# A change to a kernel

A Trainium2 kernel in raw Bass. Each change is traced through the code before it is run; then its result is given, and at the end why.

## The inputs

From the reference program:

~~~python
D_MODEL = 1024
BATCH = 1
SEQ = 256
DEPTH = 4
CHUNK = 64
N_MIXERS = 3
EPS = 1e-6
D_FF = 4 * D_MODEL
MEM_LEN = 256
X_HEADS = 4
X_HEAD_DIM = 256
X_WIDTH = X_HEADS * X_HEAD_DIM
SSM_D_INNER = 2 * D_MODEL
SSM_HEAD_DIM = 64
SSM_HEADS = SSM_D_INNER // SSM_HEAD_DIM
SSM_GROUPS = 8
SSM_HPG = SSM_HEADS // SSM_GROUPS
SSM_STATE = 128
SSM_CONV = 4
SSM_BC = SSM_GROUPS * SSM_STATE
SSM_CONV_DIM = SSM_D_INNER + 2 * SSM_BC
SSM_IN = SSM_D_INNER + SSM_CONV_DIM + SSM_HEADS + X_WIDTH
DIFF_HEADS = 8
DIFF_HEAD_DIM = 64
DIFF_V_DIM = 2 * DIFF_HEAD_DIM
DIFF_QK = DIFF_HEADS * 2 * DIFF_HEAD_DIM
DIFF_WIDTH = DIFF_HEADS * DIFF_V_DIM
DIFF_IN = 2 * DIFF_QK + DIFF_WIDTH + X_WIDTH
Q_BLOCK = 128
SGU_BLOCK = 128
SGU_GROUPS = 8
SGU_WIDTH = D_MODEL
SGU_GROUP_DIM = SGU_WIDTH // SGU_GROUPS
SGU_IN = 2 * SGU_WIDTH + X_WIDTH
N_SSM = (DEPTH + 2) // 3
N_DIFF = (DEPTH + 1) // 3
N_SGU = DEPTH // 3
kernel_name = 'hybrid_streaming_encoder_trunk'
~~~

The reference program's inputs, by name, type and shape:

~~~text
x: float32 [1, 256, 1024]
mem: float32 [1, 256, 1024]
norm_mix: float32 [4, 1024]
norm_ffn: float32 [4, 1024]
mem_norm: float32 [1024]
w_mem_kv: float32 [4, 1024, 2048]
xq_norm: float32 [4, 256]
xk_norm: float32 [4, 256]
w_ff1: float32 [4, 1024, 4096]
w_ff2: float32 [4, 4096, 1024]
w_in_ssm: float32 [2, 1024, 7200]
ssm_conv_w: float32 [2, 4, 4096]
ssm_conv_b: float32 [2, 4096]
ssm_dt_bias: float32 [2, 32]
ssm_a_log: float32 [2, 32]
ssm_d: float32 [2, 32]
ssm_gate_norm: float32 [2, 2048]
w_out_ssm: float32 [2, 3072, 1024]
w_in_diff: float32 [1, 1024, 4096]
diff_q_norm: float32 [1, 64]
diff_k_norm: float32 [1, 64]
diff_lq1: float32 [1, 64]
diff_lk1: float32 [1, 64]
diff_lq2: float32 [1, 64]
diff_lk2: float32 [1, 64]
diff_sub_norm: float32 [1, 128]
w_out_diff: float32 [1, 2048, 1024]
w_in_sgu: float32 [1, 1024, 3072]
sgu_v_norm: float32 [1, 1024]
sgu_w_s: float32 [1, 8, 128, 128]
sgu_b_s: float32 [1, 8, 128]
w_out_sgu: float32 [1, 2048, 1024]
~~~

## The kernel

This version passes the check below. Parts that the changes do not touch are left out, as marked.

~~~python
import math
from contextlib import ExitStack
import numpy as np
import concourse.bass as bass
from concourse import mybir
F32 = mybir.dt.float32
F32R = mybir.dt.float32r
I32 = mybir.dt.int32
ALU = mybir.AluOpType
ACT = mybir.ActivationFunctionType
AX = mybir.AxisListType
P = 128
D, SEQ, DEPTH, DFF = 1024, 256, 4, 4096
MEM = 256
TT = SEQ // P
XH, XD = 4, 256
DIN, SH, SG, SHD, SN, TAPS = 2048, 32, 8, 64, 128, 4
HPG = SH // SG
GW = DIN // SG
BC = SG * SN
XBC = DIN + 2 * BC
DH, DHD = 8, 64
SGG, SGW = 8, 128
EPS = 1e-6
COLS = 512
UK = 2
UNIT = UK * COLS
RING = 4
AHEAD = 4
KIND = [i % 3 for i in range(DEPTH)]
SSM, DIFF, SGU = 0, 1, 2
MIXT = {SSM: DIN // P, DIFF: D // P, SGU: D // P}
CROSS0 = 16
LAMBDA_INIT = 0.8 - 0.6 * math.exp(-0.3 * 1)
RSQRT_SEED = float(0x5F3759DF)
PC = {}
_n = 0
for _name, _w in (("norm_mix", DEPTH * 8), ("norm_ffn", DEPTH * 8), ("mem_norm", 8), ("xq", DEPTH * 2), ("xk", DEPTH * 2),
                  ("conv_w", 2 * TAPS * 32), ("conv_b", 2 * 32), ("gate", 2 * 16), ("dq", 1), ("dk", 1), ("dsub", 1), ("b_s", 8)):
    PC[_name] = _n
    _n += _w
NPC = _n
RW = {"dt_bias": 0, "a_log": 64, "ssm_d": 128, "lq1": 192, "lk1": 256, "lq2": 320, "lk2": 384}
NRW = 448
CN = {"ident": 0, "upto": 128, "after": 256, "dist": 384, "sgu_mask": 384 + 384}
NCN = CN["sgu_mask"] + 128
COST = {
    "turn": (0.85, 0.9, 0.45), "nt_turn": (0.85, 0, 0.45), "norm_sq": (1.9, 0, 0), "norm_red": (0, 1.2, 0), "norm_r": (0, 0, 0), "norm_mul": (0, 1.45, 0),
    "evac": (1.2, 0, 0), "conv": (1.0, 2.7, 0), "silu": (1.1, 0, 0), "xs_turn": (1.2, 0, 0.9), "dt": (0, 0.4, 0), "dt_turn": (0.3, 0.7, 0.2),
    "dt_soft": (0, 0.8, 0), "decay": (0.3, 0, 0.4), "ssd_mv": (0, 0, 0), "ssd_xd": (0, 0, 0), "ssd_a": (1.5, 0.6, 0.55), "ssd_m": (0, 1.8, 0), "ssd_b": (0.4, 0.85, 2.15),
    "ssd_o": (0, 1.7, 0.43), "yg_square": (1.2, 0, 0), "group_scale": (0.8, 0, 0), "d_score": (0, 2.6, 1.3), "d_exp": (2.0, 0, 0), "d_norm": (0, 1.9, 0),
    "d_turn": (0.5, 0, 0.34), "d_av": (1.2, 0, 0.64), "o_scale": (0, 1.4, 0), "x_score": (0, 0.7, 1.72), "x_exp": (1.3, 0, 0), "x_norm": (0, 0.9, 0),
    "x_turn": (0.6, 0, 0.45), "x_out": (0.6, 0.7, 1.72), "relu2": (1.3, 2.6, 0), "ff_split": (1.06, 1.23, 0), "ssq": (1.5, 0, 0), "xn": (0, 1.5, 0),
    "x_add": (0, 1.5, 0), "sgu_sq": (1.2, 0, 0), "sgu_red": (0, 1.2, 0), "sgu_scale": (0, 1.0, 0), "sgu_mix": (0, 1.0, 0.86), "sgu_mask": (0, 1.2, 0),
}
LATE = 2.0
class Job:
    def __init__(self, plan, banks, act, dve):
        self.banks, self.readers = banks, (act, dve)
        self.done = self.act = self.dve = 0
        self.before = []
        for b in banks:
            old = plan.last.get(b)
            if old is not None and old not in self.before:
                assert old.is_read(), (b, len(plan.steps))
                self.before.append(old)
            plan.last[b] = self
    def is_read(self):
        return self.done and (self.act or not self.readers[0]) and (self.dve or not self.readers[1])
    def finish(self, plan):
        plan.n_jobs += 1
        self.done = plan.n_jobs
    def read_act(self, plan):
        if self.readers[0]:
            plan.n_act += 1
            self.act = plan.n_act
    def read_dve(self, plan):
        if self.readers[1]:
            plan.n_dve += 1
            self.dve = plan.n_dve
class Plan:
    def __init__(self):
        self.steps, self.units, self.release = [], [], []
        self.n_jobs = self.n_act = self.n_dve = self.n_used = 0
        self.last, self.pair, self.misc = {}, 1, (4, 5, 6, 7)
        self.misc_at = 0
        self.threads, self.parts, self.n = [], {}, {}
        self.shared = False
        self.low_later = self.ticks = 0
        self.norm_ahead = False
        self.load, self.lo_on, self.lo_n, self.n_lo = [0.0, 0.0], [], [], [0, 0]
        self.build()
    def count(self, what):
        self.n[what] = self.n.get(what, 0) + 1
        return self.n[what]
    def step(self, kind, **kw):
        kw["kind"] = kind
        kw.setdefault("w", len(self.units))
        kw["low_later"] = self.low_later
        self.steps.append(kw)
        self.n[kind, "placed"] = self.n.get((kind, "placed"), 0) + 1
        a, d, p = COST.get(kind, (0, 0, 0))
        self.work(a, d, p)
        return kw
    def in_order(self, kind, n):
        while self.n.get((kind, "placed"), 0) < n:
            yield 1
    def work(self, act, dve, pe):
        for e, c in enumerate((act, dve)):
            self.load[e] = max(self.load[e] + c - pe, 0.0)
    def stream_job(self, act, dve):
        self.pair ^= 1
        banks = (2 * self.pair, 2 * self.pair + 1)
        self.until(lambda: all(b not in self.last or self.last[b].is_read() for b in banks))
        return Job(self, banks, act, dve)
    def misc_job(self, act, dve, read=True):
        for _ in range(len(self.misc)):
            self.misc_at += 1
            bank = self.misc[self.misc_at % len(self.misc)]
            if bank not in self.last or self.last[bank].is_read():
                break
        job = Job(self, (bank,), act, dve)
        job.finish(self)
        if read:
            job.read_act(self)
            job.read_dve(self)
        return job
    def spawn(self, thread, delay=0):
        entry = [delay, thread, len(self.units), None]
        self.threads.append(entry)
        if delay == 0:
            self.advance(entry)
        return entry
    def is_late(self, kind):
        if kind is None:
            return False
        return any(c and self.load[e] > LATE for e, c in enumerate(COST[kind][:2]))
    def advance(self, entry, early=False):
        while entry[0] <= 0 and (early or not self.is_late(entry[3])):
            try:
                said = next(entry[1])
            except StopIteration:
                self.threads.remove(entry)
                return
            entry[0], entry[3] = said if isinstance(said, tuple) else (said, None)
    def turned(self, *keys):
        return all(k in self.ready and (len(self.units) > self.ready_at[k][0] or self.ticks > self.ready_at[k][1]) for k in keys)
    def tick(self, early=False):
        self.ticks += 1
        for entry in list(self.threads):
            if early or entry[2] < len(self.units):
                entry[0] -= 1
                self.advance(entry, early)
    def until(self, there):
        for _ in range(100):
            if there():
                return
            self.tick(early=True)
        assert False
    def low_part_on(self, u):
        return 1
# ... lines 162 to 180 left out
    def block(self, form, src, weight, col, job, then):
        for n in range(4):
            self.unit(form, src, (weight, n * UK, col), job, n == 0, n == 3, self.parts[src][n], ((2 * n, 2 * n + 1),) * 2,
                      then=then if n == 3 else None)
    def evac(self, job, evac, **kw):
        job.read_act(self)
        job.read_dve(self)
        return self.step("evac", job=job, evac=evac, **kw)
    def turn(self, src, m, dst, hi, lo, gain, ready):
        job = self.misc_job(True, True)
        self.step("turn", src=src, m=m, dst=dst, hi=hi, lo=lo, gain=gain, ready=ready, job=job)
        return job
    def sum_squares(self, src, nb, x_dve=0):
        self.step("ssq", src=src, nb=nb, n=self.count("ssq"), x_dve=x_dve, rms=self.n.get("rms", 0), rms_ffn=self.n.get("rms_ffn", 0))
    def rms(self, what):
        n = self.count("rms")
        self.step("rms", what=what, n=n, ssq=self.n["ssq"])
        return n
    def rms_ffn(self):
        n = self.count("rms_ffn")
        self.step("rms_ffn", n=n, ssq=self.n["ssq"])
# ... lines 202 to 228 left out
    def normed(self, src, weight, col, groups, r, dst, n, gain):
        job = self.stream_job(True, True)
        self.block("nat", src, weight, col, job, lambda: self.row_norm(job, groups, r, dst, 4 * n, gain))
    def plain(self, form, src, weight, col, evac, **kw):
        job = self.stream_job(True, False)
        self.block(form, src, weight, col, job, lambda: self.evac(job, evac, **kw))
        return job
    def key(self, i, n):
        self.normed("mem", ("w_mem_kv", i), n * COLS, 2, ("m", self.r_m), "kT", n, ("xk", i))
    def value(self, i, n):
        if not self.units:
            job = self.v_act[n] = self.stream_job(True, False)
            def later():
                yield 2
                self.evac(job, "v", nb=n, r=("m", self.r_m))
            self.block("nat", "mem", ("w_mem_kv", i), (2 + n) * COLS, job, lambda: self.spawn(later()))
            return
        self.v_act[n] = self.plain("nat", "mem", ("w_mem_kv", i), (2 + n) * COLS, "v", nb=n, r=("m", self.r_m))
    def query(self, i, weight, col, n, r):
        self.normed("hT", weight, col + n * COLS, 2, r, "qT", n, ("xq", i))
# ... lines 249 to 274 left out
    def cross(self, i, spacing):
        for h in range(XH):
            while not self.turned(("kT", h // 2), ("qT", h // 2)):
                yield 1
            self.spawn(self.head(i, h))
            yield spacing
# ... lines 281 to 318 left out
    def x_norm(self, i):
        self.misc = (4, 5, 6, 7)
        for nb in range(2):
            self.sum_squares("x", nb, self.x_halves[nb])
        r = self.rms("x")
        n = self.count("xn")
        yield 2
        self.step("xn", n=n, rms=r)
        yield 2
        yield from self.x_turns(i, n)
    def x_turns(self, i, n):
        for m in range(4):
            self.parts["hT"].append(self.turn("xn", m, "hT", (2 * m, 2 * m + 1), (2 * m, 2 * m + 1), ("norm_mix", 8 * i + 2 * m), ("xn_new", n)))
            if m % 2:
                yield 1
    def accumulators(self):
        a = Job(self, (2 * self.pair ^ 2, (2 * self.pair ^ 2) + 1), False, True)
        b = Job(self, (2 * self.pair, 2 * self.pair + 1), False, True)
        return a, b
# ... lines 338 to 340 left out
        def added(job, nb):
            job.read_dve(self)
            self.step("x_add", job=job, nb=nb, r=r)
        def first_turns():
            if what == "turn":
                self.parts["hT"] = []
                for m in range(2):
                    self.parts["hT"].append(self.turn("x", m, "hT", (2 * m, 2 * m + 1), (2 * m, 2 * m + 1), (gain[0], gain[1] + 2 * m),
                                                      ("dve_free", a.dve)))
# ... lines 350 to 383 left out
        def unit(n, job, nb, last, then):
            key, tile, at = order[n]
            self.until(lambda: key in self.parts)
            self.unit("nat", "act", (name, tile, nb * COLS), job, n == 0, last, self.parts[key], at, then=then)
# ... lines 388 to 401 left out
        def relu2(job, b):
            nf = self.count("ff")
            job.read_act(self)
            job.read_dve(self)
            self.step("relu2", job=job, nf=nf, b=b)
            def rest():
                yield 1
                self.step("ff_split", nf=nf, b=b)
            self.spawn(rest())
        def up(b):
            job = Job(self, up_banks[b > 0], True, True)
            self.block("wide", "hT", ("w_ff1", i), b * COLS, job, lambda: relu2(job, b))
        def unit(b, k, job, nb, last, then):
            t0 = (4 * b + k) % 24
            self.unit("nat", "act", (("w_ff2", i), 4 * b + k, nb * COLS), job, b == 0 and k == 0, last, None, ((t0, t0 + 1),) * 2,
                      nf=i * nblk + b + 1, then=then)
        def down(b):
            if b == 0:
                acc.extend((Job(self, a_banks, False, True), Job(self, (6, 7), False, True)))
            for k in (0, 2):
                for nb in range(2):
                    unit(b, k, acc[nb], nb, False, None)
# ... lines 424 to 469 left out
        def conv_block(ft):
            job = self.stream_job(True, True)
            def taps():
                if 0 < ft < 16:
                    self.until(lambda: ft // 4 - 1 in xs_act)
                self.step("conv", l=l, ft=ft, half=0, job=job, n=self.count("conv"))
                self.spawn(silu(job, ft))
            self.block("feat", "hT", w, DIN + ft * P, job, taps)
        def rows(g):
            while self.decay_act is None:
                yield 1
            self.step("ssd_r", g=g, l=l, n=l * SG + g)
            ready["r", g] = True
        def gaps(g):
            while ("r", g) not in ready:
                yield 1
            self.step("ssd_gap", g=g, l=l, n=l * SG + g, decay=self.decay_act)
            ready["gap", g] = True
        def weighted(g):
            while g // 2 not in xs_act or ("gap", g) not in ready or (g and ("xd", g - 1) not in ready):
                yield 1
            self.step("ssd_xd", g=g, l=l, n=l * SG + g, xs=xs_act[g // 2], done_y=ready["y", g - 2] if g > 1 else 0)
            ready["xd", g] = True
# ... lines 493 to 527 left out
        def square(g):
            n = l * SG + g
            self.step("yg_square", g=g, n=n)
            if g in (3, 5, 7):
                self.spawn(group_norm({3: (0, 1, 2, 3), 5: (4, 5), 7: (6, 7)}[g]), 1)
            yield 1
        def group_norm(gs):
            n = self.count("gn")
            self.step("group_r", what=SSM, n=n, first=gs[0] * TT, count=len(gs) * TT, squares=("yg_sq", l * SG + gs[-1] + 1))
            yield 2, "group_scale"
            for g in gs:
                k = self.count("mix")
                self.step("group_scale", g=g, gn=n)
                yield 1, "turn"
                self.parts["mix", g] = self.turn("mix", g, "act", (g, 8 + g), (g, 8 + g), ("gate", 16 * l + 2 * g), ("mix_new", k))
# ... lines 543 to 567 left out
    def dt_chain(self, i, l, job):
        job.read_dve(self)
        self.step("dt", job=job)
        yield 1
        tj = self.misc_job(False, True)
        self.step("dt_turn", l=l, n=l + 1, dtT=job.dve, job=tj)
        yield 1
        self.step("dt_soft", l=l, n=l + 1, expa=self.n["expa"])
        yield 8
        job = self.misc_job(True, False)
        self.step("decay", n=l + 1, job=job)
        self.decay_act = job.act
    def diff(self, i, l):
# ... lines 581 to 583 left out
        def lam():
            self.step("lam", n=self.count("expa"))
            yield 0
        self.spawn(lam(), 3)
        def one(h):
# ... lines 589 to 608 left out
            if h % 4 == 3:
                self.spawn(o_norm(h // 4), 9 if h == 3 else 1)
        def heads():
            for h in range(DH):
                while not self.turned(("dq", h // 4), ("dk", h // 4)) or h // 4 not in dv_act:
                    yield 1
                self.spawn(one(h))
                yield 4
        def o_norm(half):
            n = self.count("gn")
            self.step("group_r", what=DIFF, n=n, first=8 * half, count=8, squares=("act_free", o_act[4 * half + 3]))
            yield 2, "o_scale"
            k = self.count("mix")
            self.step("o_scale", half=half, gn=n)
            for m in range(2 * half, 2 * half + 2):
                yield 1, "turn"
                self.parts["mix", m] = self.turn("mix", m, "act", (2 * m, 2 * m + 1), (8 + 2 * m, 9 + 2 * m), ("dsub", 0), ("mix_new", k))
# ... lines 626 to 648 left out
        def load():
            self.step("sgu_load", nf=self.n["ff"])
            yield 2
            self.step("sgu_mask")
        self.spawn(load(), 2)
        u_act = {}
        def squares(job, nb):
            yield 1
            self.step("sgu_red", nb=nb, n=nb + 1)
            if nb == 1:
                yield 1
                n = self.count("gn")
                self.step("group_r", what=SGU, n=n, first=0, count=16, squares=("sg_red", 2))
                yield 1
                for t in range(TT):
                    for nb in range(2):
                        yield 1, "sgu_scale"
                        self.step("sgu_scale", t=t, nb=nb, gn=n, last=t == 1 and nb == 1)
        def mixing():
            for half in range(2):
                jobs = []
                for t in range(TT):
                    jobs.append(self.misc_job(False, True))
                    self.step("sgu_mix", t=t, half=half, u_act=u_act[half], job=jobs[-1])
                    yield 1
                for m in range(2 * half, 2 * half + 2):
                    at = (2 * m, 2 * m + 1)
                    self.parts["mix", m] = self.turn("mix", m, "act", at, at, None, ("dve_free", jobs[-1].dve))
                    yield 1
# ... lines 678 to 694 left out
def bass_trunk(nc, A, out):
# ... lines 696 to 698 left out
    with ctx:
        at = [-(-nc.sbuf_base // 64) * 64]
        def sb(name, shape, dt=F32, offset=None):
            size = -(-int(np.prod(shape[1:])) * (2 if dt == mybir.dt.bfloat16 else 4) // 32) * 32
            if offset is None:
                offset = at[0]
                at[0] += size
            return nc.alloc_sbuf_tensor_at(name, shape, dt, offset=offset)
        def here():
            return at[0]
# ... lines 709 to 738 left out
        cbm = sb("cbm", [P, TT, P])
# ... lines 740 to 750 left out
        gap = [[sb("gap00", [P, HPG * P], F32, o_s2), sb("gap01", [P, HPG * P], F32, o_s2 + 2048)],
               [sb("gap10", [P, HPG * P], F32, o_act + 22 * SEQ * 4), sb("gap11", [P, HPG * P], F32, o_act + (24 + 22) * SEQ * 4)]]
        E = sb("E", [P, TT, HPG * P], F32, o_s2 + 4096)
# ... lines 754 to 759 left out
        csT = sb("csT", [P, P], F32, o_free)
        cs = sb("cs", [P, TT * SH], F32, o_free + P * 4)
        cs_rows = nc.dram_tensor("cs_rows", [2, TT * SH, P], F32, kind="Internal").ap()
        cur = [0]
        def stat(n):
            cur[0] += n
            assert cur[0] <= 272
            return st[:, cur[0] - n:cur[0]]
# ... lines 768 to 774 left out
        gq8, gx16, gsub, lam, lam2 = stat(1), stat(8), stat(1), stat(2), stat(1)
        expa, decay = stat(32), stat(64)
        dts = [xdt[:, 0, k // 4, 64 * (k % 4):64 * (k % 4) + 64] for k in range(8)]
        dt_keep = sb("dt_keep", [P, 128])
# ... lines 779 to 781 left out
        ps = ctx.enter_context(nc.psum_tensor("ps", [P, 8, 512], F32))
        def sem(name):
            return ctx.enter_context(nc.semaphore(name))
        raw_in = [sem(f"raw_in{s}") for s in range(RING)]
        w_hi, w_used = sem("w_hi"), sem("w_used")
        w_lo = [sem("w_lo_pool"), sem("w_lo_dve")]
        job_done, act_free, dve_free = sem("job_done"), sem("act_free"), sem("dve_free")
        ident_in, gain_in, pc_in, consts_in, rows_in, x_in, stored = [sem(n) for n in ("ident_in", "gain_in", "pc_in", "consts_in", "rows_in", "x_in", "stored")]
        mem_in = [sem(f"mem_in{m}") for m in range(4)]
        gap_in = [sem(f"gap_in{m}") for m in range(2)]
        zeros_in, w0_in, w_half, w0_lo = sem("zeros_in"), sem("w0_in"), sem("w_half"), sem("w0_lo")
        t0_hi, t0_lo = sem("t0_hi"), sem("t0_lo")
        tail_done, tail_added = sem("tail_done"), sem("tail_added")
        act_chain, dve_chain = sem("act_chain"), sem("dve_chain")
        setup_done, expa_done = sem("setup_done"), sem("expa_done")
        sumsq, r_new, r_ffn_new, xn_new = sem("sumsq"), sem("r_new"), sem("r_ffn_new"), sem("xn_new")
        red_new, rn_new, pool_chain = sem("red_new"), sem("rn_new"), sem("pool_chain")
        conv_in, conv_out = sem("conv_in"), sem("conv_out")
        dt_abs, dt_exp, dt_den, adt_new = sem("dt_abs"), sem("dt_exp"), sem("dt_den"), sem("adt_new")
        cs_out, gap_new, e_new, m_new, xdt_new, xw_new, yg_new, yg_sq = [sem(n) for n in ("cs_out", "gap_new", "e_new", "m_new", "xdt_new", "xw_new", "yg_new", "yg_sq")]
        gr_new, mix_new, x_pn = sem("gr_new"), sem("mix_new"), sem("x_pn")
        d_nb, d_p, d_a = sem("d_nb"), sem("d_p"), sem("d_a")
        ff_r, ff_hi, ff_lo = sem("ff_r"), sem("ff_hi"), sem("ff_lo")
        sg_in, sg_w, sg_sq, sg_red, sg_v = sem("sg_in"), sem("sg_w"), sem("sg_sq"), sem("sg_red"), sem("sg_v")
        ready_sems = {"mem_in0": mem_in[0], "mem_in1": mem_in[1], "mem_in2": mem_in[2], "mem_in3": mem_in[3], "xn_new": xn_new, "mix_new": mix_new, "dve_free": dve_free}
        ident = consts[:, CN["ident"]:CN["ident"] + P]
        upto = consts[:, CN["upto"]:CN["upto"] + P]
        after = consts[:, CN["after"]:CN["after"] + P]
        dist = consts[:, CN["dist"]:CN["dist"] + 384]
        sgu_mask = consts[:, CN["sgu_mask"]:CN["sgu_mask"] + P]
        def col(name, k=0):
            return pc[:, PC[name] + k:PC[name] + k + 1]
        def src_view(name):
            return {"mem": mix[:, :, D:2 * D], "xn": mix[:, :, 0:D], "x": x[:, :, :], "mix": mix[:, :, :]}[name]
        mem_cols = slice(PC["mem_norm"], PC["mem_norm"] + 8)
        T = {"memT": memT, "hT": hT, "act": actT}
        R = {"m": r_m, "x": r_x}
        def gains(step):
            g = step["gain"]
            if g is None:
                return None
            if g[0] == "dsub":
                return [gsub, gsub]
            return [col(g[0], g[1]), col(g[0], g[1] + 1)]
        def turn_gains(step):
            name, i = step["gain"]
            if name == "dq":
                return [gq8, gq8]
            if name == "dk":
                return [col("dk"), col("dk")]
            if name == "xq":
                return [gx16[:, 2 * i:2 * i + 1], gx16[:, 2 * i + 1:2 * i + 2]]
            return [col("xk", 2 * i), col("xk", 2 * i + 1)]
        block = ctx.enter_context(nc.Block())
        @block.sync
        def _(sp):
# ... lines 838 to 840 left out
            def mem_part(m):
                c = slice(m * 2 * P, (m + 1) * 2 * P)
                sp.dma_start(mix[:, :, D + c.start:D + c.stop], m_in[:, :, c]).then_inc(mem_in[m], 16)
            def weights(u):
                sp.dma_start(raw[:, u % RING, :], A["wstream"][u]).then_inc(raw_in[u % RING], 16)
# ... lines 846 to 863 left out
            for u in range(RING + 1, NU):
                while row_steps and row_steps[0]["w"] <= u - RING - 1:
                    s = row_steps.pop(0)
                    n = s["n"]
                    sp.wait_ge(cs_out, 16 * (s["l"] + 1))
                    if n > 1:
                        sp.wait_ge(e_new, TT * (n - 1))
                    for b in range(TT):
                        r0 = b * SH + HPG * s["g"]
                        r = cs_rows[s["l"], r0:r0 + HPG, :].rearrange("h c -> (h c)")
                        sp.dma_start(gap[n % 2][b][:, :], r.partition_broadcast(P)).then_inc(gap_in[n % 2], 16)
                sp.wait_ge(w_lo[plan.lo_on[u - RING]], plan.lo_n[u - RING])
                weights(u)
# ... lines 877 to 884 left out
        def _(pool):
            links = [0]
            low = [0]
            def link(ins):
                links[0] += 1
                ins.then_inc(pool_chain, 1)
                pool.wait_ge(pool_chain, links[0])
# ... lines 892 to 906 left out
            def over(a, groups, width):
                return a.unsqueeze(2).to_broadcast([P, groups, width])
            def heads(a, n=HPG):
                return a.rearrange("p (h c) -> p h c", h=n)
            def lo_to(n):
                while low[0] < min(n, NU):
                    u = low[0]
                    if plan.lo_on[u] == 0:
                        pool.wait_ge(w_hi, u + 1)
                        for h in range(2):
                            c = slice(h * COLS, (h + 1) * COLS)
                            ins = pool.tensor_tensor(w_lo_t[:, u % RING, c], raw[:, u % RING, c], w_hi_t[:, u % RING, c].bitcast(F32), ALU.subtract)
                        ins.then_inc(w_lo[0], 1)
                    low[0] += 1
# ... lines 921 to 923 left out
            for s in steps:
# ... lines 925 to 934 left out
                elif k == "norm_r":
# ... lines 936 to 940 left out
                    if s["r"]:
                        y2 = {"m": r_m2, "x": r_x2}[s["r"][0]]
                        total = heads(ssn[:, 0:n], TT)
                        link(pool.tensor_tensor(total, total, over(y2, TT, n // TT), ALU.mult))
                    rsqrt(r_nt[:, 0:n], ssn[:, 0:n], COLS // s["groups"]).then_inc(rn_new, 1)
                elif k == "dt_soft":
                    ee, den, z, z2, acc, big = dts[1], dts[2], dts[3], dts[4], dts[5], dts[6]
                    pool.wait_ge(dt_den, s["n"])
                    link(pool.tensor_tensor(z, ee, den, ALU.mult))
                    link(pool.tensor_tensor(z2, z, z, ALU.mult))
                    link(pool.tensor_scalar(acc, z2, 1.0 / 17, 1.0 / 15, ALU.mult, ALU.add))
                    for o in (13, 11, 9, 7, 5, 3, 1):
                        link(pool.tensor_tensor(acc, acc, z2, ALU.mult))
                        link(pool.tensor_scalar(acc, acc, 1.0 / o, None, ALU.add))
                    link(pool.tensor_tensor(acc, acc, z, ALU.mult))
                    link(pool.tensor_scalar(acc, acc, 2.0, None, ALU.mult))
                    link(pool.tensor_tensor(dt_v, acc, big, ALU.add))
                    pool.wait_ge(expa_done, s["expa"])
                    ea = expa[:, :].unsqueeze(1).to_broadcast([P, TT, SH])
                    link(pool.tensor_tensor(heads(acc, TT), heads(dt_v, TT), ea, ALU.mult))
                    pool.tensor_scalar(adt, acc, -1.0, None, ALU.mult).then_inc(adt_new, 1)
                elif k == "ssd_gap":
                    g, n = s["g"], s["n"]
                    pool.wait_ge(act_free, s["decay"])
                    pool.wait_ge(gap_in[n % 2], 32 * (n // 2 + 1))
                    for b in range(TT):
                        for h in range(HPG):
                            c, at_h = b * SH + HPG * g + h, gap[n % 2][b][:, h * P:(h + 1) * P]
                            ins = pool.tensor_scalar(at_h, at_h, cs[:, c:c + 1], 0.0, ALU.subtract, ALU.min)
                        ins.then_inc(gap_new, 1)
                elif k == "ssd_xd":
                    g = s["g"]
                    pool.wait_ge(rows_in, 16)
                    pool.wait_ge(act_free, s["xs"])
                    if s["done_y"]:
                        pool.wait_ge(job_done, s["done_y"])
                    for b in range(TT):
                        a = dt_v[:, b * SH + HPG * g:b * SH + HPG * (g + 1)]
                        ins = pool.tensor_tensor(heads(xdt[:, g % 2, b, :]), heads(xs[:, b, g * GW:(g + 1) * GW]), over(a, HPG, SHD), ALU.mult)
                    d = rw[:, RW["ssm_d"] + SH * s["l"] + HPG * g:RW["ssm_d"] + SH * s["l"] + HPG * (g + 1)]
                    for b in range(TT):
                        c = xs[:, b, g * GW:(g + 1) * GW]
                        ins = pool.tensor_tensor(heads(c), heads(c), over(d, HPG, SHD), ALU.mult)
                    ins.then_inc(xdt_new, 1)
                elif k == "group_r":
                    pool.wait_ge({"yg_sq": yg_sq, "act_free": act_free, "sg_red": sg_red}[s["squares"][0]], s["squares"][1])
                    a, n = s["first"], s["count"]
                    rsqrt(r_y[:, a:a + n], ssy[:, a:a + n], {SSM: GW, DIFF: 2 * DHD, SGU: SGW}[s["what"]]).then_inc(gr_new, 1)
            lo_to(NU)
        @block.tensor
        def _(pe):
            def banks_free(job):
                for b in job.before:
                    if b.act:
                        pe.wait_ge(act_free, b.act)
                    if b.dve:
                        pe.wait_ge(dve_free, b.dve)
            def split(job):
                pe.wait_ge(act_free, job.act)
                pe.wait_ge(dve_free, job.dve)
            def keep_busy(n):
                for _ in range(n):
                    pe.matmul(ps[:, 7, 0:P], nt[:, 0, 0:P], nt[:, 0, 0:P], start=True, stop=True)
# ... lines 1004 to 1006 left out
            for s in steps:
# ... lines 1008 to 1109 left out
                elif k == "decay":
# ... lines 1111 to 1115 left out
                    pe.matmul(ps[:, b, SH:3 * SH], upto, adt, start=True, stop=True)
                    pe.matmul(ps[0:TT * SH, b, P:2 * P], adt, upto, start=True, stop=True).then_inc(job_done, 1)
                elif k == "xs_turn":
                    pe.wait_ge(conv_out, s["conv"])
# ... lines 1120 to 1135 left out
                elif k == "ssd_b":
                    g, n, jobs = s["g"], s["n"], s["jobs"]
                    banks_free(jobs["H"])
                    pe.wait_ge(xw_new, n + 1)
                    pe.wait_ge(act_free, s["bn"])
                    pe.matmul(ps[:, jobs["H"].banks[0], 0:GW], Bn[:, :], xw[:, :], start=True, stop=True).then_inc(job_done, 1)
                    for b in range(TT):
                        job = jobs["Y", b]
                        banks_free(job)
                        pe.wait_ge(m_new, 2 * n + b + 1)
                        for h in range(HPG):
                            c0 = h * P - (h % 2) * SHD
# ... lines 1148 to 1221 left out
        def _(act):
            links = [0]
            cast = [0]
            def link(ins):
                links[0] += 1
                ins.then_inc(act_chain, 1)
                act.wait_ge(act_chain, links[0])
            def cast_to(n):
                while cast[0] < min(n, NU):
# ... lines 1231 to 1236 left out
                    if u == 0:
                        act.activation(w_hi_t[:, 0, COLS:UNIT], raw[:, 0, COLS:UNIT], ACT.Copy).then_inc(w_hi, 1)
                    else:
                        act.activation(w_hi_t[:, u % RING, :], raw[:, u % RING, :], ACT.Copy).then_inc(w_hi, 1)
                    cast[0] += 1
            def scale_of(s):
                if not s["r"]:
                    return lambda t: 1.0
                act.wait_ge(r_new, s["r"][1])
                return lambda t: R[s["r"][0]][:, t:t + 1]
            act.dma_start(pc[:, mem_cols], A["percol"][:, mem_cols]).then_inc(gain_in, 16)
            act.wait_ge(ident_in, 1)
            act.activation(junk[:, 0:P], ident, ACT.Copy).then_inc(act_chain, 1)
            links[0] += 1
            act.wait_ge(act_chain, links[0])
            act.wait_ge(w0_in, 16)
            act.activation(w_hi_t[:, 0, 0:COLS], raw[:, 0, 0:COLS], ACT.Copy).then_inc(w_half, 1)
            act.wait_ge(gain_in, 16)
            for s in steps:
# ... lines 1256 to 1263 left out
                elif k == "lam":
                    act.wait_ge(setup_done, 2)
                    act.activation(lam, lam, ACT.Exp).then_inc(expa_done, 1)
                elif k == "expa":
                    act.wait_ge(rows_in, 16)
                    act.activation(expa[:, :], rw[:, RW["a_log"] + SH * s["l"]:RW["a_log"] + SH * (s["l"] + 1)], ACT.Exp).then_inc(expa_done, 1)
                elif k == "ssq":
                    sums = ss_mem if s["src"] == "mem" else ss_x
# ... lines 1272 to 1322 left out
                elif k == "evac":
                    job, e = s["job"], s["evac"]
                    c = slice(s["nb"] * COLS, (s["nb"] + 1) * COLS)
                    dst = {"v": v, "dv": dv, "z": mix, "gelu": mix}[e]
                    f = {"v": ACT.Copy, "dv": ACT.Copy, "z": ACT.Silu, "gelu": ACT.Gelu}[e]
                    scale = scale_of(s) if e != "z" else lambda t: 1.0
                    act.wait_ge(job_done, job.done)
                    for t in range(TT):
                        ins = act.activation(dst[:, t, c], ps[:, job.banks[t], :], f, scale=scale(t))
                    ins.then_inc(act_free, 1)
                elif k == "conv":
# ... lines 1334 to 1336 left out
                    for f in (2 * h, 2 * h + 1):
                        c = s["l"] * TAPS * 32 + 3 * 32 + s["ft"] + f
                        ins = act.activation(dst[:, f, :], ps[:, job.banks[h], (f % 2) * SEQ:(f % 2 + 1) * SEQ], ACT.Identity,
                                             bias=col("conv_b", s["l"] * 32 + s["ft"] + f), scale=col("conv_w", c))
                    ins.then_inc(act_free if h else conv_in, 1)
                elif k == "silu":
                    dst = xsT[:, :, :] if s["ft"] < 16 else bcT[:, s["ft"] - 16:s["ft"] - 12, :]
                    act.wait_ge(dve_free, s["dve"])
                    act.activation(dst, dst, ACT.Silu).then_inc(conv_out, 1)
                elif k == "dt_turn":
                    act.wait_ge(dt_abs, s["n"])
                    act.activation(dts[1], dts[0], ACT.Exp, scale=-1.0).then_inc(dt_exp, 1)
                elif k == "decay":
                    act.wait_ge(job_done, s["job"].done)
                    b = s["job"].banks[0]
                    act.activation(decay[:, :].rearrange("p (a c) -> p a c", a=2), ps[:, b, 0:P].rearrange("p (a c) -> p a c", a=2)[:, :, 0:SH], ACT.Exp)
                    act.wait_ge(setup_done, 2)
                    act.activation(cs[:, :], ps[:, b, SH:3 * SH], ACT.Copy)
                    act.activation(csT[0:TT * SH, :], ps[0:TT * SH, b, P:2 * P], ACT.Copy).then_inc(act_free, 1)
                    act.wait_ge(act_free, s["job"].act)
                    act.dma_start(cs_rows[s["n"] - 1], csT[0:TT * SH, :]).then_inc(cs_out, 16)
                elif k == "xs_turn":
                    for t, job in enumerate(s["jobs"]):
                        act.wait_ge(job_done, job.done)
                        act.activation(xs[:, t, s["k"] * COLS:(s["k"] + 1) * COLS], ps[:, job.banks[0], :], ACT.Copy).then_inc(act_free, 1)
                elif k == "ssd_a":
                    jobs = s["jobs"]
                    n = s["n"]
                    for b in range(TT):
                        if s["done_y"][b]:
                            act.wait_ge(job_done, s["done_y"][b])
                        act.wait_ge(gap_new, TT * n + b + 1)
                        act.activation(E[:, b, :], gap[n % 2][b][:, :], ACT.Exp).then_inc(e_new, 1)
                    act.wait_ge(job_done, jobs["B"].done)
                    act.activation(Bn[:, :], ps[:, jobs["B"].banks[0], 0:P], ACT.Copy).then_inc(act_free, 1)
                elif k == "ssd_b":
                    job = s["jobs"]["H"]
                    act.wait_ge(job_done, job.done)
                    act.activation(hst[:, :], ps[:, job.banks[0], 0:GW], ACT.Copy).then_inc(act_free, 1)
                elif k == "yg_square":
                    act.wait_ge(yg_new, s["n"] + 1)
                    for t in range(TT):
                        ins = act.activation(junk[:, 0:GW], mix[:, t, s["g"] * GW:(s["g"] + 1) * GW], ACT.Square,
                                             accum_out=ssy[:, TT * s["g"] + t:TT * s["g"] + t + 1])
                        if t == 0:
                            link(ins)
                    ins.then_inc(yg_sq, 1)
                    act.wait_ge(yg_sq, s["n"] + 1)
                elif k == "group_scale":
                    act.wait_ge(gr_new, s["gn"])
                    for t in range(TT):
                        m = mix[:, t, s["g"] * GW:(s["g"] + 1) * GW]
                        ins = act.activation(m, m, ACT.Copy, scale=r_y[:, TT * s["g"] + t:TT * s["g"] + t + 1])
                    ins.then_inc(mix_new, 1)
                elif k == "d_exp":
                    h = s["h"]
                    act.wait_ge(d_nb, h + 1)
                    for m in range(2):
                        for t in range(TT):
                            a = dS[:, h % 2, m, 0:P] if t == 0 else dS[:, h % 2, m, P:384]
                            q = 4 * (h % 2) + 2 * t + m
                            ins = act.activation(a, a, ACT.Exp, bias=dnb[:, q:q + 1], accum_out=dsm[:, q:q + 1])
                    ins.then_inc(d_p, 1)
                elif k == "d_turn":
                    act.wait_ge(job_done, s["job"].done)
                    act.activation(daT[:, :], ps[:, s["job"].banks[0], 0:384], ACT.Copy).then_inc(act_free, 1)
                elif k == "d_av":
                    h, job = s["h"], s["job"]
                    act.wait_ge(job_done, job.done)
                    for t in range(TT):
                        r = drs[:, 4 * (h % 2) + 2 * t:4 * (h % 2) + 2 * t + 1]
                        o = ps[:, job.banks[0], t * P:(t + 1) * P]
                        act.activation(mix[:, t, h * P:(h + 1) * P], o, ACT.Copy, scale=r)
                        q = 8 * (h // 4) + 4 * t + h % 4
                        ins = act.activation(junk[:, 0:P], o, ACT.Square, scale=r, accum_out=ssy[:, q:q + 1])
# ... lines 1412 to 1429 left out
                elif k == "x_turn":
                    act.wait_ge(job_done, s["job"].done)
                    act.activation(xpT[:, s["n"] % 2, :], ps[:, s["job"].banks[0], :], ACT.Copy).then_inc(act_free, 1)
                elif k == "x_out":
                    act.wait_ge(job_done, s["job"].done)
                    t0 = CROSS0 + 2 * s["h"]
                    act.activation(act_hi[:, t0:t0 + 2, :].rearrange("p a b -> p (a b)"), ps[:, s["job"].banks[0], :], ACT.Copy).then_inc(act_free, 1)
                elif k == "relu2":
                    job, r = s["job"], rf[s["nf"] % 2]
# ... lines 1439 to 1446 left out
                elif k == "ff_split":
                    act.wait_ge(ff_r, s["nf"])
                    t0 = 4 * s["b"] % 24
                    act.activation(act_hi[:, t0:t0 + 4, :].rearrange("p a b -> p (a b)"), rf[s["nf"] % 2][:, :], ACT.Copy).then_inc(ff_hi, 1)
            cast_to(NU)
        @block.vector
        def _(dve):
            links = [0]
            def link(ins):
                links[0] += 1
                ins.then_inc(dve_chain, 1)
                dve.wait_ge(dve_chain, links[0])
            def over(a, groups, width):
                return a.unsqueeze(2).to_broadcast([P, groups, width])
            def heads(a, n=HPG):
                return a.rearrange("p (h c) -> p h c", h=n)
            low = [0]
            def lo_to(n):
                while low[0] < min(n, NU):
                    u = low[0]
                    if u == 0:
                        dve.wait_ge(w_hi, 1)
                        dve.tensor_tensor(w_lo_t[:, 0, COLS:UNIT], raw[:, 0, COLS:UNIT], w_hi_t[:, 0, COLS:UNIT].bitcast(F32), ALU.subtract).then_inc(w_lo[1], 1)
                    elif plan.lo_on[u] == 1:
                        dve.wait_ge(w_hi, u + 1)
                        dve.tensor_tensor(w_lo_t[:, u % RING, :], raw[:, u % RING, :], w_hi_t[:, u % RING, :].bitcast(F32), ALU.subtract)\
                            .then_inc(w_lo[1], 1)
                    low[0] += 1
            dve.memset(nt[:, 0, 0:P], 0.0).then_inc(zeros_in, 1)
            dve.wait_ge(w_half, 1)
            dve.tensor_tensor(w_lo_t[:, 0, 0:COLS], raw[:, 0, 0:COLS], w_hi_t[:, 0, 0:COLS].bitcast(F32), ALU.subtract).then_inc(w0_lo, 1)
            dve.wait_ge(gain_in, 16)
            for s in steps:
# ... lines 1480 to 1528 left out
                elif k == "norm_mul":
# ... lines 1530 to 1534 left out
                    for t in range(TT):
                        y, p = heads(nt[:, t, :], ng), heads(ps[:, job.banks[t], :], ng)
                        rn = over(r_nt[:, t * ng:(t + 1) * ng], ng, COLS // ng)
                        if s["r"]:
# ... lines 1539 to 1558 left out
                elif k == "dt":
                    dve.wait_ge(job_done, s["job"].done)
                    dve.tensor_copy(dtT[0:SH, :], ps[0:SH, s["job"].banks[0], 0:SEQ]).then_inc(dve_free, 1)
                elif k == "dt_turn":
                    dve.wait_ge(rows_in, 16)
                    dve.wait_ge(job_done, s["job"].done)
                    raw_dt, acc, big = dts[0], dts[5], dts[6]
                    bias = rw[:, RW["dt_bias"] + SH * s["l"]:RW["dt_bias"] + SH * (s["l"] + 1)].unsqueeze(1).to_broadcast([P, TT, SH])
                    dve.tensor_tensor(heads(acc, TT), heads(ps[:, s["job"].banks[0], 0:2 * SH], TT), bias, ALU.add).then_inc(dve_free, 1)
                    dve.wait_ge(dve_free, s["job"].dve)
                    link(dve.tensor_scalar(big, acc, 0.0, None, ALU.max))
                    dve.scalar_tensor_tensor(out=raw_dt, in0=acc, scalar=-1.0, in1=acc, op0=ALU.mult, op1=ALU.max).then_inc(dt_abs, 1)
                elif k == "dt_soft":
                    dve.wait_ge(dt_exp, s["n"])
                    link(dve.tensor_scalar(dts[2], dts[1], 2.0, None, ALU.add))
                    dve.reciprocal(dts[2], dts[2]).then_inc(dt_den, 1)
                elif k == "ssd_a":
                    jc = s["jobs"]["C"]
                    dve.wait_ge(job_done, jc.done)
                    dve.tensor_tensor(cbm[:, :, :], ps[:, jc.banks[0], 0:2 * P].rearrange("p (t c) -> p t c", t=TT),
                                      upto.unsqueeze(1).to_broadcast([P, TT, P]), ALU.mult).then_inc(dve_free, 1)
                elif k == "ssd_m":
                    g = s["g"]
                    dve.wait_ge(act_free, s["decay"])
                    dve.wait_ge(xdt_new, s["n"] + 1)
                    dve.tensor_tensor(heads(xw[:, :]), heads(xdt[:, g % 2, 0, :]), over(decay[:, HPG * g:HPG * (g + 1)], HPG, SHD), ALU.mult)\
                        .then_inc(xw_new, 1)
                    for b in range(TT):
                        dve.wait_ge(dve_free, s["jobs"]["C"].dve)
                        dve.wait_ge(e_new, TT * s["n"] + b + 1)
                        dve.tensor_tensor(heads(E[:, b, :]), heads(E[:, b, :]), cbm[:, b, :].unsqueeze(1).to_broadcast([P, HPG, P]), ALU.mult)\
                            .then_inc(m_new, 1)
                elif k == "ssd_b":
                    g, jobs = s["g"], s["jobs"]
                    for b in range(TT):
                        c = xs[:, b, g * GW:(g + 1) * GW]
                        job = jobs["Y", b]
                        dve.wait_ge(job_done, job.done)
                        y = ps[:, job.banks[0], :].rearrange("p (h c) -> p h c", h=HPG)[:, :, 0:SHD]
                        dve.tensor_tensor(heads(c), y, heads(c), ALU.add).then_inc(dve_free, 1)
                        dve.wait_ge(dve_free, job.dve)
                elif k == "ssd_o":
                    g, job = s["g"], s["job"]
                    dve.wait_ge(job_done, job.done)
                    dve.tensor_tensor(heads(yo[:, :]), heads(ps[:, job.banks[0], 0:GW]),
                                      over(decay[:, SH + HPG * g:SH + HPG * (g + 1)], HPG, SHD), ALU.mult).then_inc(dve_free, 1)
                    dve.wait_ge(dve_free, job.dve)
                    c = xs[:, 1, g * GW:(g + 1) * GW]
                    link(dve.tensor_tensor(c, c, yo[:, :], ALU.add))
                    dve.wait_ge(act_free, s["z_act"])
                    for b in range(TT):
                        c, m = xs[:, b, g * GW:(g + 1) * GW], mix[:, b, g * GW:(g + 1) * GW]
                        ins = dve.tensor_tensor(m, m, c, ALU.mult)
                    ins.then_inc(yg_new, 1)
                elif k == "o_scale":
                    dve.wait_ge(gr_new, s["gn"])
                    for t in range(TT):
                        m = heads(mix[:, t, s["half"] * COLS:(s["half"] + 1) * COLS], 4)
                        a = 8 * s["half"] + 4 * t
                        ins = dve.tensor_tensor(m, m, over(r_y[:, a:a + 4], 4, P), ALU.mult)
# ... lines 1619 to 1647 left out
                elif k == "sgu_mask":
                    dve.wait_ge(consts_in, 16)
                    dve.wait_ge(sg_in, 32)
                    dve.tensor_tensor(wsT[:, :, :], wsT[:, :, :], sgu_mask.unsqueeze(1).to_broadcast([P, SGG, P]), ALU.mult).then_inc(sg_w, 1)
                elif k == "sgu_red":
                    nb = s["nb"]
                    dve.wait_ge(sg_sq, s["n"])
                    sq = qT[:, 4 * nb:4 * nb + 4, :].rearrange("p a b -> p (a b)")
                    dve.tensor_reduce(ssy[:, 8 * nb:8 * nb + 8], heads(sq, 8), AX.X, ALU.add).then_inc(sg_red, 1)
                elif k == "sgu_scale":
                    t, nb = s["t"], s["nb"]
# ... lines 1659 to 1692 left out
                elif k == "x_out":
                    dve.wait_ge(act_free, s["job"].act)
                    t0 = CROSS0 + 2 * s["h"]
                    dve.tensor_tensor(act_lo[:, t0:t0 + 2, :].rearrange("p a b -> p (a b)"), ps[:, s["job"].banks[0], :],
                                      act_hi[:, t0:t0 + 2, :].rearrange("p a b -> p (a b)").bitcast(F32), ALU.subtract).then_inc(dve_free, 1)
                elif k == "relu2":
                    job, r = s["job"], rf[s["nf"] % 2]
# ... lines 1700 to 1708 left out
                elif k == "ff_split":
                    dve.wait_ge(ff_hi, s["nf"])
                    t0 = 4 * s["b"] % 24
                    dve.tensor_tensor(act_lo[:, t0:t0 + 4, :].rearrange("p a b -> p (a b)"), rf[s["nf"] % 2][:, :],
                                      act_hi[:, t0:t0 + 4, :].rearrange("p a b -> p (a b)").bitcast(F32), ALU.subtract).then_inc(ff_lo, 1)
                elif k == "x_add":
                    job = s["job"]
# ... lines 1716 to 1735 left out
def columns(a):
    return np.ascontiguousarray(a.reshape(-1, P).T)
# ... lines 1738 to 1750 left out
def kernel(**inputs):
# ... lines 1752 to 1773 left out
    aps = {k[3:]: nc.dram_tensor(k, v.shape, F32, kind="ExternalInput").ap() for k, v in arrays.items()}
    out = nc.dram_tensor("out_0", a["x"].shape, F32, kind="ExternalOutput").ap()
# ... lines 1776 to 1779 left out
~~~

## The check

Each version is built for the chip and then run in the instruction-level simulator with its race detector on. The run must end, and the outputs must be finite and agree with the reference within bounds. A version can fail by a data race, a semaphore race, a deadlock, NaN or inf, wrong values, a read of memory that it has not written, or a refusal by the build. The simulator fills memory that was never written with NaN and refuses most reads of bytes that still belong to an earlier tile. The race detector takes semaphore waits and drains, with what follows from them, as order. Queue order serves between TensorE's matmuls and transposes, except in the row-tile case below; on another engine it does not order a compute instruction's write after an earlier compute instruction's read, whatever the distance. It also counts as data races, when nothing orders them, two engines on one PSUM bank and 32-partition quadrant, reads included; two matmuls from different row tiles of one tiling mode into one bank and quadrant; and two Pool instructions in which different Q7 cores both read or both write the same 16 partitions, the cores being counted from each operand's start partition. A wait on an engine's compute instruction covers its earlier compute instructions. Most reads of SBUF or PSUM bytes last written under another tensor's name are refused, padding included.

## Change 1, to the kernel above

~~~diff
--- before.py
+++ after.py
@@ -47,7 +47,7 @@
 COST = {
     "turn": (0.85, 0.9, 0.45), "nt_turn": (0.85, 0, 0.45), "norm_sq": (1.9, 0, 0), "norm_red": (0, 1.2, 0), "norm_r": (0, 0, 0), "norm_mul": (0, 1.45, 0),
     "evac": (1.2, 0, 0), "conv": (1.0, 2.7, 0), "silu": (1.1, 0, 0), "xs_turn": (1.2, 0, 0.9), "dt": (0, 0.4, 0), "dt_turn": (0.3, 0.7, 0.2),
-    "dt_soft": (0, 0.8, 0), "decay": (0.3, 0, 0.4), "ssd_mv": (0, 0, 0), "ssd_xd": (0, 0, 0), "ssd_a": (1.5, 0.6, 0.55), "ssd_m": (0, 1.8, 0), "ssd_b": (0.4, 0.85, 2.15),
+    "dt_soft": (0, 0.8, 0), "decay": (0.3, 0, 0.4), "ssd_mv": (0, 0, 0), "ssd_xd": (0, 0, 0), "ssd_a": (2.6, 0.6, 0.55), "ssd_m": (0, 1.8, 0), "ssd_b": (0.4, 0.85, 2.15),
     "ssd_o": (0, 1.7, 0.43), "yg_square": (1.2, 0, 0), "group_scale": (0.8, 0, 0), "d_score": (0, 2.6, 1.3), "d_exp": (2.0, 0, 0), "d_norm": (0, 1.9, 0),
     "d_turn": (0.5, 0, 0.34), "d_av": (1.2, 0, 0.64), "o_scale": (0, 1.4, 0), "x_score": (0, 0.7, 1.72), "x_exp": (1.3, 0, 0), "x_norm": (0, 0.9, 0),
     "x_turn": (0.6, 0, 0.45), "x_out": (0.6, 0.7, 1.72), "relu2": (1.3, 2.6, 0), "ff_split": (1.06, 1.23, 0), "ssq": (1.5, 0, 0), "xn": (0, 1.5, 0),
@@ -798,7 +798,7 @@
         red_new, rn_new, pool_chain = sem("red_new"), sem("rn_new"), sem("pool_chain")
         conv_in, conv_out = sem("conv_in"), sem("conv_out")
         dt_abs, dt_exp, dt_den, adt_new = sem("dt_abs"), sem("dt_exp"), sem("dt_den"), sem("adt_new")
-        cs_out, gap_new, e_new, m_new, xdt_new, xw_new, yg_new, yg_sq = [sem(n) for n in ("cs_out", "gap_new", "e_new", "m_new", "xdt_new", "xw_new", "yg_new", "yg_sq")]
+        cs_out, e_new, m_new, xdt_new, xw_new, yg_new, yg_sq = [sem(n) for n in ("cs_out", "e_new", "m_new", "xdt_new", "xw_new", "yg_new", "yg_sq")]
         gr_new, mix_new, x_pn = sem("gr_new"), sem("mix_new"), sem("x_pn")
         d_nb, d_p, d_a = sem("d_nb"), sem("d_p"), sem("d_a")
         ff_r, ff_hi, ff_lo = sem("ff_r"), sem("ff_hi"), sem("ff_lo")
@@ -959,15 +959,6 @@
                     ea = expa[:, :].unsqueeze(1).to_broadcast([P, TT, SH])
                     link(pool.tensor_tensor(heads(acc, TT), heads(dt_v, TT), ea, ALU.mult))
                     pool.tensor_scalar(adt, acc, -1.0, None, ALU.mult).then_inc(adt_new, 1)
-                elif k == "ssd_gap":
-                    g, n = s["g"], s["n"]
-                    pool.wait_ge(act_free, s["decay"])
-                    pool.wait_ge(gap_in[n % 2], 32 * (n // 2 + 1))
-                    for b in range(TT):
-                        for h in range(HPG):
-                            c, at_h = b * SH + HPG * g + h, gap[n % 2][b][:, h * P:(h + 1) * P]
-                            ins = pool.tensor_scalar(at_h, at_h, cs[:, c:c + 1], 0.0, ALU.subtract, ALU.min)
-                        ins.then_inc(gap_new, 1)
                 elif k == "ssd_xd":
                     g = s["g"]
                     pool.wait_ge(rows_in, 16)
@@ -1351,7 +1342,7 @@
                     b = s["job"].banks[0]
                     act.activation(decay[:, :].rearrange("p (a c) -> p a c", a=2), ps[:, b, 0:P].rearrange("p (a c) -> p a c", a=2)[:, :, 0:SH], ACT.Exp)
                     act.wait_ge(setup_done, 2)
-                    act.activation(cs[:, :], ps[:, b, SH:3 * SH], ACT.Copy)
+                    act.activation(cs[:, :], ps[:, b, SH:3 * SH], ACT.Copy, scale=-1.0)
                     act.activation(csT[0:TT * SH, :], ps[0:TT * SH, b, P:2 * P], ACT.Copy).then_inc(act_free, 1)
                     act.wait_ge(act_free, s["job"].act)
                     act.dma_start(cs_rows[s["n"] - 1], csT[0:TT * SH, :]).then_inc(cs_out, 16)
@@ -1361,12 +1352,15 @@
                         act.activation(xs[:, t, s["k"] * COLS:(s["k"] + 1) * COLS], ps[:, job.banks[0], :], ACT.Copy).then_inc(act_free, 1)
                 elif k == "ssd_a":
                     jobs = s["jobs"]
-                    n = s["n"]
+                    n, g = s["n"], s["g"]
+                    act.wait_ge(gap_in[n % 2], 32 * (n // 2 + 1))
                     for b in range(TT):
                         if s["done_y"][b]:
                             act.wait_ge(job_done, s["done_y"][b])
-                        act.wait_ge(gap_new, TT * n + b + 1)
-                        act.activation(E[:, b, :], gap[n % 2][b][:, :], ACT.Exp).then_inc(e_new, 1)
+                        for h in range(HPG):
+                            c = b * SH + HPG * g + h
+                            ins = act.activation(E[:, b, h * P:(h + 1) * P], gap[n % 2][b][:, h * P:(h + 1) * P], ACT.Exp, bias=cs[:, c:c + 1])
+                        ins.then_inc(e_new, 1)
                     act.wait_ge(job_done, jobs["B"].done)
                     act.activation(Bn[:, :], ps[:, jobs["B"].banks[0], 0:P], ACT.Copy).then_inc(act_free, 1)
                 elif k == "ssd_b":
@@ -1586,7 +1580,8 @@
                     for b in range(TT):
                         dve.wait_ge(dve_free, s["jobs"]["C"].dve)
                         dve.wait_ge(e_new, TT * s["n"] + b + 1)
-                        dve.tensor_tensor(heads(E[:, b, :]), heads(E[:, b, :]), cbm[:, b, :].unsqueeze(1).to_broadcast([P, HPG, P]), ALU.mult)\
+                        dve.scalar_tensor_tensor(out=heads(E[:, b, :]), in0=heads(E[:, b, :]), scalar=1.0,
+                                                 in1=cbm[:, b, :].unsqueeze(1).to_broadcast([P, HPG, P]), op0=ALU.min, op1=ALU.mult)\
                             .then_inc(m_new, 1)
                 elif k == "ssd_b":
                     g, jobs = s["g"], s["jobs"]
~~~

### Trace

1. The hunks, in order.
   - `COST["ssd_a"]`: ACT cost 1.5 becomes 2.6. This feeds `load` and `is_late`, so step placement may shift.
   - Semaphore `gap_new` is no longer created.
   - Pool's `ssd_gap` branch is deleted: 2 blocks x 4 heads of in-place subtract and min on `gap`.
   - ACT `decay`: `cs` is now written with `scale=-1.0`.
   - ACT `ssd_a`: waits `gap_in[n % 2]` and issues 8 Exp activations of [128,128] with `bias=cs[:, c:c+1]`. `e_new` still rises once per `b`.
   - DVE `ssd_m`: the multiply by `cbm` becomes `scalar_tensor_tensor` with min 1.0, then multiply.

2. Arithmetic. Before: E = exp(min(row[i] - cs[j], 0)). After: E = exp(row[i] + (-cs[j])), then min(E, 1). Exp is monotone, so min(exp(d), 1) equals exp(min(d, 0)) apart from table error near 0. The Trainium skill (ScalarE: Activation LUTs) gives out = func(scale * in + bias), with the affine as one fused multiply-add, so scale 1 and bias -cs yield the same difference. Column index: g=0, b=0, h=0 gives c=0; g=3, b=1, h=2 gives 32+12+2=46; g=7, b=1, h=3 gives 32+28+3=63. `cs` has 64 columns, so all are in range. The removed Pool code used the same `b * SH + HPG * g + h`.

3. Does another printed reader of `cs` need the old sign? The rows come from `csT`, copied from PSUM columns `P:2 * P` without the new scale and stored by `act.dma_start(cs_rows[...], csT...)`. The printed reads of `cs` were the deleted Pool line and the new bias. The sign change stays consistent.

4. Who orders the bias read? It is a same-engine read-after-write on ACT. The write to `cs` is followed by the `csT` activation with `.then_inc(act_free, 1)` and then `act.wait_ge(act_free, s["job"].act)`. A wait on the later instruction covers the earlier `cs` write. The `cs_rows` DMA follows that wait, the row loads wait `cs_out`, and `ssd_a` waits for those loads. Every bias read therefore follows the finished write, under the same tensor name.

5. `gap_in` counts. For each n, SP issues two DMAs of 16 on `gap_in[n % 2]`.
   - n=0: the wait is 32 on semaphore 0.
   - n=1: the wait is 32 on semaphore 1.
   - n=7: 32*(3+1)=128 on semaphore 1.
   - n=8, the second SSM layer: 160 on semaphore 0.
   - n=15: 256 on semaphore 1.

   Could increments for n+2 satisfy the wait for n? SP's row loop waits `e_new >= TT * (n - 1)` before loading n. For n=2 that is 2, which is both blocks of n=0, and ACT increments those after its `gap_in` wait for n=0. The two loads of one n both land before 32 is reached. No semaphore race appears.

6. Is `gap` overwritten while ACT still reads it? `ins.then_inc(e_new, 1)` sits on the fourth head's Exp and covers heads 0 to 2. SP's wait before load n therefore covers all eight reads of n-2. Pool no longer touches `gap`, so no Pool read is left unordered.

7. Writes to `E`. `done_y[b]` is waited before the block's first Exp, as before, and guards PE's reads of the previous group; DVE's in-place pass precedes those PE reads through `m_new`. For the first group `gap_in` is still upstream, formerly through Pool and now directly. The four head slices 0:128 to 384:512 are disjoint. DVE waits `e_new >= 2n+b+1`, and the count per group remains 2.

8. Waits lost with the Pool branch: `act_free >= decay`, `gap_in`, and the `gap_new` edge from Pool to ACT. `ssd_xd` for g=0 writes `xdt[:, 0, ...]`, whose bytes are also `dts`. Are the readers of `dts` done?
   - ACT's read of `dts[0]` precedes `dt_exp`, which DVE waits before `dt_den`, which Pool waits in `dt_soft`.
   - DVE's reads of `acc` precede `dt_abs`, on the same chain.
   - Pool's own arithmetic is linked, except the last `pool.tensor_scalar(adt, acc, -1.0, ...)`, which reads `dts[5]`.

   Formerly `adt_new`, PE `decay`, ACT `decay` and Pool's `act_free` wait closed that read. Now the only ACT wait in `ssd_xd` is `act_free >= s["xs"]`, so the edge survives if the xs turn follows decay on ACT, or if a linked Pool instruction (such as `norm_r`) intervenes. The placement in `ssm` is left out.

9. Weight of step 8. If neither edge exists, this is Pool against Pool, a write after an earlier read, over the same partitions and therefore the same Q7 cores. By the stated rule, queue order alone would not serve. However, `ssd_xd` itself reads `xs` into `xdt` and then writes the same `xs` with no link in between, in a version that passes, so that pair is evidently not flagged; but there the writing instruction also reads the same `xs` slice, which is not so for `dts[5]`. The suspicion stays possible, not certain.

10. Other Pool-to-ACT edges. `gap_new` also told ACT that Pool's earlier queue had finished. The printed ACT consumers of Pool results wait on named semaphores (`r_new`, `gr_new`). `ssd_xd` results reach DVE by `xdt_new`. No printed reader depended on `gap_new` alone.

11. Deadlock. ACT formerly waited `gap_new`, which waited `gap_in`; now it waits `gap_in` directly. SP's row load for a step with w sits before `weights(w + 5)`, and the earlier loop trips need low parts only up to unit w. The dependence set is no larger than before. The `ssd_gap` step still exists and sets `ready["gap", g]`; its placement does nothing on the printed engines.

12. Overflow. For i < j the difference is positive and no longer clamped before Exp. The sum of `dt * exp(a_log)` over up to 128 positions may pass about 88, giving +inf in E. DVE takes min(inf, 1)=1, then multiplies by `cbm`, which is exactly 0 there through `upto`: 1*0=0. No NaN arises and PE sees finite values. Whether the inputs reach overflow is not printed. The stated requirement is on outputs; an intermediate inf remains a risk if it is counted by itself.

13. Operand legality. The bias is [128,1] fp32 in SBUF. `scalar_tensor_tensor` is already used in `dt_turn`; here it has [128,4,128] operands, with `in1` broadcast over the heads and an immediate scalar. Both inputs start at partition 0, so the two-quadrant rule on the Trainium skill's VectorE page is not met. The operands are fp32 in SBUF.

14. Cost change. It only delays yielding threads; `until` ticks with `early=True`, which bypasses lateness. Bank reuse is still asserted by `Job`. The omitted threads prevent a full count, but all waits derive from the plan's numbers.

15. Weighing. The riskiest new access is ACT's bias read of `cs`, closed by `act.wait_ge(act_free, s["job"].act)`. The clamp moved after Exp is closed by `op0=ALU.min` before the masked multiply. Two risks remain: an intermediate inf being counted, and Pool's unlinked `acc` read before the first `xdt` write. Neither is established by the printed lines. The forecast is a pass.

Verdict before the run: it passes the check (chance of passing: 68 in 100).

### Result

The version produced NaN or inf.

~~~text
NonfiniteError: dt.float32@gap00_80_set:[[512, 128], [1, 128]]_acted has 1288 nonfinite elements, 7.861328125%
~~~

## Trying a fix

Step 12 found this fault. The shape [[512, 128], [1, 128]] on `gap00` is one head of block 0 for an even n; 1288 of its 16384 unclamped Exp results, 7.861328125%, are non-finite before DVE's min. The clamp must precede Exp: `Relu` supplies it on ACT. The edge that step 8 suspected is also covered, through `adt_new`.

~~~diff
--- before.py
+++ after.py
@@ -963,4 +963,5 @@
                     g = s["g"]
                     pool.wait_ge(rows_in, 16)
+                    pool.wait_ge(adt_new, s["l"] + 1)
                     pool.wait_ge(act_free, s["xs"])
                     if s["done_y"]:
@@ -1343,5 +1344,5 @@
                     act.activation(decay[:, :].rearrange("p (a c) -> p a c", a=2), ps[:, b, 0:P].rearrange("p (a c) -> p a c", a=2)[:, :, 0:SH], ACT.Exp)
                     act.wait_ge(setup_done, 2)
-                    act.activation(cs[:, :], ps[:, b, SH:3 * SH], ACT.Copy, scale=-1.0)
+                    act.activation(cs[:, :], ps[:, b, SH:3 * SH], ACT.Copy)
                     act.activation(csT[0:TT * SH, :], ps[0:TT * SH, b, P:2 * P], ACT.Copy).then_inc(act_free, 1)
                     act.wait_ge(act_free, s["job"].act)
@@ -1360,6 +1361,8 @@
                         for h in range(HPG):
                             c = b * SH + HPG * g + h
-                            ins = act.activation(E[:, b, h * P:(h + 1) * P], gap[n % 2][b][:, h * P:(h + 1) * P], ACT.Exp, bias=cs[:, c:c + 1])
-                        ins.then_inc(e_new, 1)
+                            at_h = gap[n % 2][b][:, h * P:(h + 1) * P]
+                            ins = act.activation(at_h, at_h, ACT.Relu, bias=cs[:, c:c + 1], scale=-1.0)
+                        link(ins)
+                        act.activation(E[:, b, :], gap[n % 2][b][:, :], ACT.Exp, scale=-1.0).then_inc(e_new, 1)
                     act.wait_ge(job_done, jobs["B"].done)
                     act.activation(Bn[:, :], ps[:, jobs["B"].banks[0], 0:P], ACT.Copy).then_inc(act_free, 1)
~~~

Relu(cs - row) is at least 0, so Exp with scale -1 equals exp(min(row - cs, 0)) and stays at or below about 1. `link` orders the four in-place writes before Exp, and `e_new` still rises twice per group, after the last `gap` read. The `adt_new` wait assumes one increment per SSM layer. The subtraction and clamp stay off Pool. Left-out overlays or a Pool edge formerly given by `gap_new` are the remaining risk. Chance of passing: 85 in 100.

The patched version passed the check.

The run confirms that Exp's results are finite once `Relu` bounds its argument; the patched version was not run on a chip. The patch cures that fault, but gives up the subtraction inside Exp's own affine and adds a `link` wait per block. `op0=ALU.min` is now redundant. That step 8's edge was lost rests on left-out placement; the `adt_new` wait was not tested alone and may be more order than needed.

## Why change 1 failed

The check's rule decides: NaN or inf fails, and the message shows that it looks at an activation's result, not only at outputs. Before the change, Pool's `0.0, ALU.subtract, ALU.min` held Exp's argument at or below 0.

By the code's arithmetic a chip would likely be unharmed: min(inf, 1) is 1 and the `upto` mask in `cbm` should zero it. This was not run, and the mask's values are not printed.

The trace in hindsight. Step 12 reached the cause and then dismissed it, on the ground that "The stated requirement is on outputs". The check also lists "NaN or inf" among the failures without limiting it to outputs; the step did not weigh that wording.

It also left the size open, although the deleted `0.0, ALU.subtract, ALU.min` was the only printed bound on Exp's argument, and the sums run over up to 128 positions. Step 2's equality holds mathematically, but not for every intermediate. Step 15 then ranked the inf as a mere risk and called the moved clamp closed by `op0=ALU.min`, which acts only after Exp has already produced the inf.

The second suspicion, in steps 8 and 9, was Pool's read of `dts[5]` before `ssd_xd` writes `xdt`. The failing run named no race, and the patched version adds the `adt_new` wait there, so the runs neither confirm nor clear it. This settles nothing about the chip.

To carry over. When a clamp is moved from before an Exp to after it, bound the Exp's unclamped argument over masked elements too, because this check rejects an inf in the activation's own result even if later instructions would remove it.
